# A change to a kernel

A Trainium2 kernel in Tile. Each change is traced through the code before it is run; then its result is given, and at the end why.

## The inputs

From the reference program:

~~~python
D_MODEL = 1024
BATCH = 1
SEQ = 512
DEPTH = 2
N_A = DEPTH // 2
N_B = DEPTH - N_A
N_VRES = max(N_A - 1, 0)
HEAD_DIM = 64
N_HEADS = D_MODEL // HEAD_DIM
D_FF = 4 * D_MODEL
DECAY_LORA = 64
AAA_LORA = 64
MV_LORA = 32
GATE_LORA = 160
Q_BLOCK = 128
N_MOD = 6
NORM_EPS = 1e-6
GN_EPS = 64e-5
L2_EPS = 1e-12
DEPTH_2 = 1
DN_HEADS = 8
DN_HEAD_DIM = 128
DN_WIDTH = DN_HEADS * DN_HEAD_DIM
CONV_K = 5
CHUNK = 64
MLA_HEADS = 8
Q_LORA = 512
KV_LORA = 256
NOPE_DIM = 128
ROPE_DIM = 64
V_DIM = 128
QK_DIM = NOPE_DIM + ROPE_DIM
MLA_WIDTH = MLA_HEADS * V_DIM
ROPE_THETA = 10000.0
N_EXPERTS = 16
CAPACITY_FACTOR = 2
D_EXPERT = 1024
N_BRANCHES = 2
EPS = 1e-6
IN_SPLITS = (3 * DN_WIDTH,
             DN_WIDTH,
             2 * DN_HEADS,
             2 * DN_HEADS,
             Q_LORA,
             KV_LORA,
             ROPE_DIM,
             N_BRANCHES * D_MODEL)
N_IN = sum(IN_SPLITS)
_drawn_inputs = setup_inputs
def setup_inputs(seed=0):
    out = dict(first_inputs(seed))
    for name, value in second_inputs(seed + 1).items():
        if name != "x":
            out[name + "_2"] = value
    return out
def setup_inputs(seed=0):
    import zlib
    import numpy as np
    out = dict(_drawn_inputs(seed))
    spreads = {}
    factors = {'rw_w1': 8.0,
     'rw_w2': 8.0,
     'rw_kk': 5.01,
     'rw_ka': 4.448,
     'rw_lnw': 4.926,
     'rw_lnb': 8.0,
     'kv_norm_g': 8.0,
     'kv_mod_b': 8.0,
     'kv_kg': 8.0,
     'fx_qg': 8.0,
     'final_g': 2.766,
     'b_mod_2': 3.941,
     'g_mix_2': 5.59,
     'a_log_2': 2.767,
     'dn_o_gain_2': 7.481,
     'q_gain_2': 8.0,
     'w_uq_2': 4.487,
     'kv_gain_2': 8.0,
     'g_ffn_2': 4.936}
    for name, (base, spread) in spreads.items():
        noise = np.random.default_rng([zlib.crc32(name.encode()), seed]).standard_normal(out[name].shape)
        drawn = base * np.exp(spread * noise) if base else spread * noise
        out[name] = __import__('jax').numpy.asarray(drawn.astype(out[name].dtype))
    for name, factor in factors.items():
        out[name] = (out[name] * factor).astype(out[name].dtype)
    return out
~~~

## The kernel

This version passes the check below. Parts that the changes do not touch are left out, as marked.

~~~python
import contextlib
import itertools
import numpy as _np
import concourse.bass as bass
import concourse.bacc as _bacc
import concourse.tile as _tile
from concourse import mybir
from concourse.bass_utils import run_bass_kernel_spmd as _run
F32 = mybir.dt.float32
F32R = mybir.dt.float32r
I32 = mybir.dt.int32
AF = mybir.ActivationFunctionType
OP = mybir.AluOpType
# ... lines 14 to 17 left out
T = 512
# ... lines 19 to 31 left out
PR = 1
PRG = 0
NPRE = 2
PPL = 2
PCTX = lambda self: contextlib.nullcontext()
BR = 0
CUT = (0, 4, 6, 8)
# ... lines 39 to 44 stand in the diff
FG = ()
G4 = 3
GA_ = (0, 0, 0, 0, 2, 2, 1, 0)
GB_ = (0, 0, 0, 0, 2, 2, 2, 2)
SK = (0, 0)
# ... lines 50 to 70 left out
def _consts():
# ... lines 72 to 76 left out
    c["gmask"] = _np.concatenate([s < t, s <= t], 1)
    s1 = _np.tile((_np.arange(512) % 64 != 0)[None], (128, 1))
    for nh in (1, 2):
        hs, sl = _np.zeros((128, 2, 32)), _np.zeros((128, 8, nh))
        for hd in range(nh):
            for a in range(2):
                for b in (0, 16):
                    hs[hd * 64:hd * 64 + 128 // nh, a, nh * a + hd + b] = 1
                    for j in range(4):
                        sl[32 * j + nh * a + hd + b, 4 * a + j, hd] = 1
        c[f"hsum{nh}"], c[f"hsel{nh}"] = hs.reshape(128, 64), sl.reshape(128, 8 * nh)
    c["part"] = _np.stack([i % 32 >= 16, _np.where(i % 32 < 16, 1, -1)], 1)
    s2 = _np.concatenate([_np.zeros((128, 384)), _np.where(i[None, :] <= i[:, None], 0.0, -1e30)], 1)
    c["bo2"] = i[:, None] // 64 == _np.arange(2)[None]
    c["modsel"] = (i[:, None] % 32 == i[None, :] % 32) * 1.0
# ... lines 92 to 95 left out
    c["qscale"] = _np.where(i[:, None] % 16 == 0, 128.0 ** -0.5, 1.0)
    c["invf"] = (10000.0 ** (-(i % 32) / 32.0))[:, None]
    rot = _np.zeros((128, 128))
    for m in range(128):
        rot[m + 32 if m % 64 < 32 else m - 32, m] = -1.0 if m % 64 < 32 else 1.0
    c["rot"] = rot
    c["iota64"] = _np.tile(_np.arange(1, 65)[None], (128, 1))
    vals = [1e-6, 64e-5, 4e-6, 1e-12]
    c["eps"] = _np.tile(_np.array(vals)[None], (128, 1))
    out, off, o = [], {}, 0
    for k, v in c.items():
        v = v.astype(_np.float32)
        out.append(v)
        off[k] = (o, v.shape[1])
        o += v.shape[1]
    masks = _np.stack([s1, s2]).astype(_np.float32)
    return _np.ascontiguousarray(_np.concatenate(out, 1)), off, masks
_COLS = [
    ("c", 8), ("c_2", 8), ("mod_b", 96), ("norm_mix_g", 16), ("norm_mlp_g", 16),
    ("rw_mu", 48), ("rw_w0", 8), ("rw_a0", 8), ("rw_kk", 8), ("rw_ka", 8), ("rw_rk", 8),
    ("rw_lnw", 8), ("rw_lnb", 8),
    ("kv_norm_g", 8), ("kv_mod_b", 16), ("final_g", 8), ("b_mod_2", 48), ("g_mix_2", 8),
    ("g_ffn_2", 8), ("conv_w_2", 120), ("g_final_2", 8), ("q_gain_2", 4), ("kv_gain_2", 2),
    ("dn_o_gain_2", 1),
]
_HEADS = [("kv_kg", 64, 2), ("fx_qg", 64, 2), ("kv_fb", 16, 1)]
def _pcols(inp):
    out, off, o = [], {}, 0
    for n, k in _COLS:
        out.append(_np.asarray(inp[n]).reshape(k, 128).T)
        off[n] = o
        o += k
    for n, k, r in _HEADS:
        v = _np.concatenate([_np.asarray(inp[n]).reshape(k)] * r)
        v = _np.concatenate([v, _np.zeros(128 - v.size, v.dtype)])
# ... lines 131 to 133 left out
    return _np.ascontiguousarray(_np.concatenate(out, 1)), off
class K:
    def __init__(self, tc, nc, A, coff, poff):
        self.tc, self.nc, self.A = tc, nc, A
        self.coff, self.poff = coff, poff
# ... lines 139 to 144 stand in the diff
        return f"{s}{self.n}"
    def s(self, dt=F32, shape=None):
        if self.fs:
            return self.fp.tile([128, 512], dt, name=self.nm("f"), tag="f")
        return self.sp.tile([128, 512] if shape is None else shape, dt, name=self.nm("s"), tag="s")
    def psr(self):
        return self.bank("b")
    def ps(self):
        return self.bank("f" if self.fb else "b")
    def cst(self, name):
        o, w = self.coff[name]
        return self.C[:, o:o + w]
    def mask(self, i):
        t = self.wp.tile([128, 512], F32, name=self.nm("mask"), bufs=1)
        self.nc.sync.dma_start(t, self.A["masks"][i])
        return t
    def col(self, name, i=0, n=1):
        o = self.poff[name] + i
        return self.P[:, o:o + n]
    def open_weights(self, wel=2048):
        self.wel = wel
        self.wcm = self.tc.tile_pool(name=self.nm("wp"), bufs=2, side="right", reuse_waits="tile")
        self.wp = self.wcm.__enter__()
    def close_weights(self):
        self.wcm.__exit__(None, None, None)
    def wsplit(self, src, shape, lo_eng=None):
        nc = self.nc
        raw = self.wp.tile(shape, F32, name=self.nm("wr"), tag="wr")
# ... lines 173 to 179 stand in the diff
        (lo_eng or nc.vector).tensor_tensor(lo, raw, hi.bitcast(F32), op=OP.subtract)
        return hi, lo
    def wsplit_slots(self, W):
        nc = self.nc
        out = []
# ... lines 185 to 189 left out
    def split(self, src, hi=None, lo=None, lo_eng=None):
        nc = self.nc
        hi = hi or self.s(F32R)
        lo = lo or self.s(F32R)
        nc.scalar.activation(hi, src, AF.Copy)
        (lo_eng or nc.vector).tensor_tensor(lo, src, hi.bitcast(F32), op=OP.subtract)
        return hi, lo
    def dense_fm(self, W, h, n0, n1, use, kt0=0):
        self.dense_cols(W, h, [[(c, min(128, n1 - c))] for c in range(n0, n1, 128)], use, kt0)
    def dense_cols(self, W, h, tiles, use, kt0=0, pre=(), first=0):
# ... lines 200 to 203 left out
        for n, (m0, m1) in enumerate(zip(m0s, m0s[1:])):
# ... lines 205 to 215 left out
            with self.tc.issue_after(self.hold.ins) if late else contextlib.nullcontext():
                if n < len(pre):
                    hi, lo = pre[n]
                    if not isinstance(hi, list):
                        hi, lo = ([t[:, k] for k in range(nk)] for t in (hi, lo))
                else:
                    hi, lo = self.wsplit([(slice(a, a + w), W[kt0 * 128:(kt0 + nk) * 128, c:c + w].rearrange("(k p) n -> p k n", p=128))
                                          for a, c, w in runs], [128, nk, o])
                    hi, lo = ([t[:, k] for k in range(nk)] for t in (hi, lo))
# ... lines 225 to 236 left out
        self.dense_tmc(W, h, [[(c, 512)] for c in range(n0, n1, 512)], use)
    def dense_tmc(self, W, h, blocks, use):
# ... lines 239 to 241 left out
        for cb, runs in enumerate(blocks):
            pts = [self.ps() for _ in range(4)]
            ks = self.wel // 512
            for k0 in range(0, nk, ks):
                src, o = [], 0
# ... lines 247 to 250 left out
                hi, lo = self.wsplit(src, [128, kn, w])
# ... lines 252 to 260 left out
    def headsum(self, pss, sqs, a, nh):
        for j, sq in enumerate(sqs):
            self.nc.tensor.matmul(pss[32 * j:32 * j + 32], self.cst(f"hsum{nh}")[:, a * 32:a * 32 + 32], sq,
                                  start=(a == 0), stop=(a == 1), skip_group_check=True)
    def spread(self, r, nh):
# ... lines 266 to 271 left out
        sel = []
        for g in range(2):
            t = self.s(F32R)
            nc.vector.tensor_copy(t.rearrange("p (h m) -> p h m", m=m),
                                  self.cst(f"hsel{nh}")[:, g * n:g * n + n].unsqueeze(2).to_broadcast([128, n, m]))
            sel.append(t)
        def get(i):
            o = (i % 4) * 128
            pt = self.ps()
            nc.tensor.matmul(pt, sel[i // 4][:, o:o + 128], rr, start=True, stop=True)
            return pt
        return get
    def mod_setup(self):
        nc = self.nc
        self.crep = {}
        for n in ("c", "c_2"):
            ca = self.cp.tile([128, 8], F32, name=self.nm("ca"))
            nc.scalar.activation(ca, self.col(n, 0, 8), AF.Silu)
            r = self.cp.tile([128, 8, 32], F32, name=self.nm("crep"))
            nc.vector.tensor_copy(r, ca.unsqueeze(2).to_broadcast([128, 8, 32]))
            self.crep[n] = r
    def mod_gen(self, jobs):
        nc = self.nc
        steps = [(job, hb, kh, j) for job in jobs for hb in range(2) for kh in range(2) for j in (0, 2)]
        def load(i):
            (_, W, v, _, _), hb, kh, j = steps[i]
            raw = self.mq.tile([128, 2, 512], F32, name=self.nm("mr"), tag="mr", bufs=4)
            r0, c0 = kh * 512 + j * 128, v * 1024 + hb * 512
            nc.sync.dma_start(raw, W[r0:r0 + 256, c0:c0 + 512].rearrange("(k p) n -> p k n", p=128))
            return raw
        held = [load(i) for i in range(3)]
        for i, ((cn, W, v, bias, out), hb, kh, j) in enumerate(steps):
            if i + 3 < len(steps):
                held.append(load(i + 3))
            raw = held.pop(0)
# ... lines 307 to 310 left out
            for d in range(2):
                q = slice(32 * (j + d), 32 * (j + d) + 32)
                nc.tensor.matmul(pt[q], self.crep[cn][:, kh * 4 + j + d, :], raw[:, d],
                                 start=(kh == 0), stop=(kh == 1), skip_group_check=True)
            if kh and j:
                nc.vector.transpose(tp[:, hb * 16:hb * 16 + 16, :].rearrange("p a b -> p (a b)"), pt)
                if hb:
                    po = self.bank("m")
                    nc.tensor.matmul(po[:, :32], self.cst("modsel"), tp[:, :, 0], start=True, stop=True)
# ... lines 320 to 323 left out
    def mod_vgen(self, jobs):
        nc = self.nc
        steps = [(job, hb, k) for job in jobs for hb in range(2) for k in range(0, 8, 2)]
        def load(i):
            (_, W, v, _, _), hb, k = steps[i]
            raw = self.mq.tile([128, 2, 512], F32, name=self.nm("mr"), tag="mr", bufs=4)
# ... lines 330 to 332 left out
        held = [load(i) for i in range(3)]
        for i, ((cn, W, v, bias, out), hb, k) in enumerate(steps):
            if i + 3 < len(steps):
                held.append(load(i + 3))
            raw = held.pop(0)
# ... lines 338 to 345 left out
            if hb and k == 6:
                pt = self.bank("m")
                a3 = acc.rearrange("p h (m i) -> p (h m) i", i=128)
                for j in range(4):
                    q = slice(32 * j, 32 * j + 32)
                    nc.tensor.matmul(pt[q, 0:256], self.cst("ones")[:, 0:32], a3[:, :, q], start=True, stop=True,
                                     skip_group_check=True)
# ... lines 353 to 363 left out
    def sumsq(self, xT, w=None):
# ... lines 365 to 378 left out
        pt = self.ps()
        for k, t in enumerate(terms):
            nc.tensor.matmul(pt, self.cst("ones"), t, start=(k == 0), stop=(k == len(terms) - 1))
# ... lines 382 to 384 left out
    def rstd_of(self, pt):
        nc = self.nc
        ln = self.s()
        nc.scalar.activation(ln, pt, AF.Ln, scale=1.0 / D, bias=self.cst("eps")[:, 0:1])
        r = self.s()
        nc.scalar.activation(r, ln, AF.Exp, scale=-0.5)
        return r
# ... lines 392 to 399 left out
        nc.scalar.activation(l2, p2, AF.Ln, scale=1.0 / D, bias=e[:, 3:4])
# ... lines 401 to 407 left out
    def norm_mod(self, xT, rstd, G, sh, new=None):
        nc = self.nc
        out, ts, hs = [], [], []
        for k in range(len(xT) + 2):
# ... lines 412 to 415 left out
            if 0 < k <= len(xT):
                j = k - 1
                hi, lo = (new(), new()) if new else (self.s(F32R), self.s(F32R))
# ... lines 419 to 427 left out
            if k > 1:
                j = k - 2
                hi, lo = out[j]
# ... lines 431 to 435 left out
    def mod_pgen(self, job):
        nc = self.nc
        cn, W, v, bias, out = job
        held = []
        for i in range(8):
            r0, c0 = i % 4 * 256, v * 1024 + i // 4 * 512
            raw = self.s(), self.s()
# ... lines 443 to 447 left out
        for i in range(8):
            raw, pt = held.pop(0), pts[i // 4]
# ... lines 450 to 455 left out
        for i, pt in enumerate(pts):
            tp = self.s()
            nc.vector.transpose(tp, pt)
            nc.tensor.matmul(po[:, i * 16:i * 16 + 16], self.cst("modsel"), tp[:, 0:512:32], start=(i == 0), stop=(i == 1),
                             skip_group_check=True)
# ... lines 461 to 464 left out
    def rwkv(self, x_dram, G, sh, gt, xT):
        nc, tc, A = self.nc, self.tc, self.A
        C0 = float(_np.exp(-0.5))
        self.open_weights(1024)
        rstd = self.rstd_fm(xT)
# ... lines 470 to 520 left out
        def decay(p):
            fs = slice(p * 128, p * 128 + 128)
# ... lines 523 to 573 left out
        held = []
# ... lines 575 to 578 left out
        def make_r(p, pt):
# ... lines 580 to 584 left out
            W = self.wp.tile([128, 8, 65], F32, name=self.nm("W"), tag="w65")
# ... lines 586 to 602 left out
            for tt in range(4):
                nc.tensor.matmul(pbon[:, tt * 16 + 2 * p:tt * 16 + 2 * p + 2], prod[:, tt * 128:tt * 128 + 128],
                                 self.cst("bo2"), start=(p == 0 and tt == 0), stop=(p == 7 and tt == 3),
                                 skip_group_check=True)
            self.spare(SR[p % 2])
            v3 = lambda x, hf: x[:, hf * 256:hf * 256 + 256].rearrange("p (c t) -> p c t", t=64)
            for hf in range(2):
# ... lines 610 to 612 left out
                cs = slice(hf * 4, hf * 4 + 4)
# ... lines 614 to 622 left out
        idn = self.cst("ident")
        Y = [[None, None] for tt in range(4)]
        with tc.tile_pool(name="rwb", bufs=2, side="right", reuse_waits="tile") as bp:
# ... lines 626 to 633 left out
            def prepare(hf):
# ... lines 635 to 638 left out
                for p in range(8):
# ... lines 640 to 643 left out
                    for hd in range(2):
                        q = slice(hd * 64, hd * 64 + 64)
                        for ci in range(4):
                            cs = slice(ci * 128, ci * 128 + 128)
# ... lines 648 to 685 left out
                P = bp.tile([128, 32, 32], F32, name=self.nm("P"), tag="p4", bufs=P4)
# ... lines 687 to 730 left out
                st = self.mp.tile([128, 2, 8], F32, name=self.nm("st"), tag="st8", bufs=4)
# ... lines 732 to 743 left out
            GH = []
# ... lines 745 to 866 left out
        for tt in range(2):
# ... lines 868 to 870 left out
        for p in range(8):
# ... lines 872 to 875 left out
            G, H = GH[p]
# ... lines 877 to 891 left out
    def mlp(self, xT, G, sh, gt, up, down, sp, fill, pre=(), prime=None):
        nc = self.nc
        rstd = self.rstd_fm(xT)
# ... lines 895 to 917 left out
        nc.scalar.activation(r, pss, AF.Ln, scale=1.0 / n, bias=self.cst("eps")[:, 0:1])
        nc.scalar.activation(r, r, AF.Exp, scale=-0.5)
        return self.spread(r, 2)
    def attend(self, units, score, finish, ahead=2):
        held = [score(u) for u in units[:ahead]]
# ... lines 923 to 927 left out
    def fox(self, xT, Gkv, shkv, G, sh, gt):
        nc, tc, A = self.nc, self.tc, self.A
# ... lines 930 to 933 left out
        vpm = tc.tile_pool(name="vp", bufs=1, side="right", reuse_waits="tile")
        vp = vpm.__enter__()
        self.open_weights(1024)
        rstd = self.rstd_fm(xT)
# ... lines 938 to 978 left out
        on = self.s()
# ... lines 980 to 1009 left out
        idn = self.cst("ident")
# ... lines 1011 to 1059 left out
            st = self.mp.tile([128, 4], F32, name=self.nm("st"), tag="st", bufs=8)
# ... lines 1061 to 1093 left out
        xT = self.load_x(xd)
# ... lines 1095 to 1121 left out
    def behind(self, by=1000000, slots=True):
        tc = self.tc
        p, fs, fb = tc.cur_priority, self.fs, self.fb
        tc.cur_priority = p + by
        self.fs, self.fb = slots, True
        yield
        self.fs, self.fb = fs, fb
        tc.cur_priority = p
    def run(self, gen):
        for _ in gen:
# ... lines 1132 to 1147 left out
        for i, (W, kt0, nk, tiles, h, use, tm) in enumerate(chunks):
# ... lines 1149 to 1171 left out
    def fm_chunks(self, W, cols, h, use, nk=8, kt0=0, per=1):
# ... lines 1173 to 1176 left out
    def dn_gates(self, pt):
        nc, A = self.nc, self.A
# ... lines 1179 to 1181 left out
        T = lambda n: self.mp.tile([128, 4, 16], F32, name=n, bufs=1)
        B, Gm, w, e, l, sm = (T(n) for n in ("gB", "gG", "gw", "ge", "gl", "gs"))
# ... lines 1184 to 1186 left out
        pt = self.ps()
        for tt in range(4):
            nc.tensor.transpose(pt[:, tt * 32:tt * 32 + 32], t[0:32, tt * 128:tt * 128 + 128], self.cst("ident")[0:32, 0:32])
# ... lines 1190 to 1192 left out
        nc.vector.tensor_scalar(B, B, 0.5, 0.5, op0=OP.mult, op1=OP.add)
        nc.vector.scalar_tensor_tensor(e, Gm, -1.0, Gm, op0=OP.mult, op1=OP.max)
        nc.scalar.activation(e, e, AF.Exp, scale=-1.0)
# ... lines 1196 to 1219 left out
        nc.vector.tensor_tensor(BL, B, EL, op=OP.mult)
        return dict(B=B, G=Gm, EG=EG, ET=ET, nEG=nEG, nB=nB, BL=BL)
    def tri_inverse2(self, bp, UB):
        nc = self.nc
        P = bp.tile([128, 32, 32], F32, name=self.nm("P"), tag="p4", bufs=P4)
# ... lines 1225 to 1269 left out
        H = [slice(0, 64), slice(64, 128)]
        T2 = bp.tile([128, 16, 64], F32, name=self.nm("T2"), tag="p4", bufs=P4)
        W2 = bp.tile([128, 16, 64], F32, name=self.nm("W2"), tag="p4", bufs=P4)
        idn = self.cst("ident")
# ... lines 1274 to 1302 left out
        nc.scalar.activation(y, pt, AF.Identity, scale=cw(2))
# ... lines 1304 to 1307 left out
        nc.scalar.activation(th, y, AF.Tanh, scale=0.5)
        nc.vector.scalar_tensor_tensor(y, th, 1.0, y, op0=OP.add, op1=OP.mult)
        return y
    def dn_group(self, bp, tiles, gi, gs, Zs, out):
        nc = self.nc
        idn = self.cst("ident")
# ... lines 1314 to 1332 left out
        nc.scalar.activation(r, pss, AF.Ln, bias=self.cst("eps")[:, 2:3])
        nc.scalar.activation(r, r, AF.Exp, scale=-0.5)
# ... lines 1335 to 1388 left out
        col = lambda t, c, d, i: t[:, c, d * 8 + 4 * gi + i:d * 8 + 4 * gi + i + 1]
        for st in range(4):
# ... lines 1391 to 1451 left out
        st = self.mp.tile([128, 4, 4], F32, name=self.nm("so"), tag="so", bufs=2)
        rs = self.mp.tile([128, 4, 4], F32, name=self.nm("so"), tag="so", bufs=2)
        for tt in range(4):
# ... lines 1455 to 1458 left out
        nc.scalar.activation(rs, st, AF.Ln, scale=1.0 / 128, bias=self.cst("eps")[:, 0:1])
        nc.scalar.activation(rs, rs, AF.Exp, scale=-0.5)
        hg = self.mp.tile([128, 1], F32, name="hg", bufs=1)
        nc.vector.tensor_scalar(hg, self.col("dn_o_gain_2"), 0.5, None, op0=OP.mult)
        for tt in range(4):
# ... lines 1464 to 1474 left out
    def mixer(self, H, bpm):
        nc, tc, A = self.nc, self.tc, self.A
# ... lines 1477 to 1479 left out
        gpm = tc.tile_pool(name="gp", bufs=NG, side="right", reuse_waits="tile")
        self.gp = gpm.__enter__()
        W = A["w_in_2"]
# ... lines 1483 to 1491 left out
        def use_z(i, pt):
            t = self.s()
            nc.scalar.activation(t, pt, AF.Tanh, scale=0.5)
            nc.vector.scalar_tensor_tensor(t, t, 1.0, pt, op0=OP.add, op1=OP.mult)
            Zs.append(self.keep(t))
        def use_g(i, pt):
            t = self.s()
            nc.scalar.activation(t, pt, AF.Tanh, scale=0.5)
# ... lines 1500 to 1506 left out
            self.run(self.mla_gen(cks, H, ym))
        self.run(self.dn_group(bp, lambda: tA, 0, gs, Zs, yd))
        self.run(self.dn_group(bp, lambda: [self.fetch(t) for t in tB], 1, gs, Zs, yd))
        gpm.__exit__(None, None, None)
        bpm.__exit__(None, None, None)
# ... lines 1512 to 1518 stand in the diff
        def use_o(first):
            def use(m, pt):
                t = self.fetch(Gt[m if first else 8 + m])
                if first:
# ... lines 1523 to 1533 left out
    def rope_tables(self):
        nc = self.nc
        pi = self.s(I32)
        nc.sync.dma_start(pi, self.A["pos"].to_broadcast([128, 512]))
# ... lines 1538 to 1541 left out
        nc.vector.tensor_scalar(k, ang, float(1 / (2 * _np.pi)), big, op0=OP.mult, op1=OP.add)
        nc.vector.tensor_scalar(k, k, -big, None, op0=OP.add)
        two_pi = 2 * _np.pi
# ... lines 1545 to 1552 left out
        sn, cs = self.s(), self.s()
# ... lines 1554 to 1558 left out
    def rope(self, x, cs, sn, rows=128):
        nc = self.nc
        q = slice(0, rows)
        pr = self.ps()
# ... lines 1563 to 1567 left out
    def mla_gen(self, cks, H, out):
        nc, A = self.nc, self.A
        raw, nq, nk = [], [], []
        kr, tb, acc = [None], [None], [None]
        new = lambda dt=F32: self.gp.tile([128, 512], dt, name=self.nm("g"), tag="g")
        def use_c(m, pt):
# ... lines 1574 to 1577 left out
            i, n, dst, gain = (m, 2, nk, "kv_gain_2") if m < 2 else (m - 3, 4, nq, "q_gain_2")
# ... lines 1579 to 1585 left out
            nc.tensor.matmul(acc[0], self.cst("ones"), sq, start=(i == 0), stop=(i == n - 1))
# ... lines 1587 to 1628 left out
        W, wu, wk = A["w_in_2"], A["w_uq_2"], A["w_ukv_2"]
# ... lines 1630 to 1639 left out
        idn = self.cst("ident")
# ... lines 1641 to 1652 left out
        def score(u):
# ... lines 1654 to 1666 left out
            st = self.mp.tile([128, 4], F32, name=self.nm("st"), tag="st", bufs=8)
# ... lines 1668 to 1701 left out
        held = [score(u) for u in units[:MA]]
# ... lines 1703 to 1709 left out
    def route(self, xT, G, sh, meanwhile):
        nc, A = self.nc, self.A
        idn = self.cst("ident")
# ... lines 1713 to 1718 left out
        with self.behind(BR, slots=False):
# ... lines 1720 to 1727 left out
            nc.tensor.matmul(pc[:, 0:16], self.cst("ones"), cb[:, 0], start=True, stop=True)
            nc.vector.tensor_copy(cb[:, 1], pc[:, 0:16])
        p4 = self.psr()
        for k in range(KT):
# ... lines 1732 to 1736 left out
            nc.tensor.matmul(p4[j:j + 32], wg[:, k], xT[k], start=(k < 4), stop=False, skip_group_check=True)
            nc.tensor.matmul(p4[j:j + 32], w1, sq, start=False, stop=(k > 3), skip_group_check=True)
# ... lines 1739 to 1741 left out
        for tt in range(4):
            nc.tensor.matmul(pl[:, tt * 32:tt * 32 + 32], l4[:, tt * 128:tt * 128 + 128], self.cst("modsel")[:, 0:32],
                             start=(tt == 0), stop=(tt == 3), skip_group_check=True)
        rs = self.mp.tile([128, 4], F32, name="rs", bufs=1)
        v = pl[:, 0:128].rearrange("p (t e) -> p t e", e=32)
        nc.scalar.activation(rs, v[:, :, 16], AF.Sqrt, scale=1.0 / D, bias=self.cst("eps")[:, 0:1])
        self.tc.keep_in_program_order(nc.scalar.preload_act_table(AF.Exp))
        nc.vector.reciprocal(rs, rs)
        aff = self.mp.tile([128, 4, 16], F32, name="aff", bufs=1)
        st = self.mp.tile([128, 4, 2], F32, name="rst", bufs=1)
        nc.vector.tensor_tensor(aff, v[:, :, 0:16], rs.unsqueeze(2).to_broadcast([128, 4, 16]), op=OP.mult)
        nc.vector.tensor_tensor(aff, aff, cb[:, 1:2].to_broadcast([128, 4, 16]), op=OP.add)
        nc.vector.tensor_reduce(st[:, :, 0], aff, axis=AX.X, op=OP.max)
        nc.vector.tensor_tensor(aff, aff, st[:, :, 0:1].to_broadcast([128, 4, 16]), op=OP.subtract)
        nc.scalar.activation(aff, aff, AF.Exp)
        nc.vector.tensor_reduce(st[:, :, 1], aff, axis=AX.X, op=OP.add)
        nc.vector.reciprocal(st[:, :, 1], st[:, :, 1])
        nc.vector.tensor_tensor(aff, aff, st[:, :, 1:2].to_broadcast([128, 4, 16]), op=OP.mult)
        q = slice(0, 16)
        pa = self.ps()
# ... lines 1762 to 1785 stand in the diff
        ht = []
        def token_major(rs):
            for tt in range(4):
                row = []
                for b in range(2):
                    pt = self.ps()
                    for j in range(4):
                        nc.tensor.transpose(pt[:, j * 128:j * 128 + 128], xT[4 * b + j][:, tt * 128:tt * 128 + 128], idn)
                    t, hi, lo = self.s(), self.s(F32R), self.s(F32R)
                    nc.scalar.activation(t, pt, AF.Copy, scale=rs[:, tt:tt + 1])
                    nc.scalar.activation(hi, t, AF.Copy)
                    nc.gpsimd.tensor_tensor(lo, t, hi.bitcast(F32), op=OP.subtract)
                    row.append((hi, lo))
                ht.append(row)
        aff, pos = self.route(xT, gain, sh, token_major)
# ... lines 1801 to 1845 stand in the diff
            U = [self.ps() for _ in range(2)]
# ... lines 1847 to 1853 stand in the diff
                            for e in range(2):
# ... lines 1855 to 1866 stand in the diff
                nc.scalar.activation(sg, G[n], AF.Silu)
                nc.vector.tensor_tensor(sg, U[n], sg, op=OP.mult)
                pt = self.ps()
                for j in range(4):
                    nc.tensor.transpose(pt[:, j * 128:j * 128 + 128], sg[:, j * 128:j * 128 + 128], idn)
# ... lines 1872 to 1874 left out
            def down(pt, w, k):
                for i in range(len(w[0])):
                    for e in range(2):
                        q = slice(64 * e, 64 * e + 64)
                        o = ((k + i) % 4) * 128 + 64 * e
                        n = w[e][i].shape[-1]
                        last = nc.tensor.matmul(pt[q, :n], HT[(k + i) // 4][:, o:o + 64], w[e][i], start=(k + i == 0), stop=(k + i == 7),
                                                skip_group_check=True)
                return last
            def add(py, ms):
                n = 128 * len(ms)
                hi, lo = self.s(F32R), self.s(F32R)
                nc.scalar.activation(hi[:, :n], py[:, :n], AF.Copy, scale=gate[:, pr:pr + 1])
                nc.vector.scalar_tensor_tensor(lo[:, :n], py[:, :n], gate[:, pr:pr + 1], hi[:, :n].bitcast(F32), op0=OP.mult, op1=OP.subtract)
                for j, m in enumerate(ms):
                    js = slice(j * 128, j * 128 + 128)
                    pt = self.ps()
                    nc.tensor.matmul(pt, hi[:, js], OT[pr], start=True, stop=False)
                    nc.tensor.matmul(pt, lo[:, js], OT[pr], start=False, stop=True)
                    nc.vector.scalar_tensor_tensor(xT[m], pt, gt[:, m:m + 1], xT[m], op0=OP.mult, op1=OP.add)
            def square(m, add_to=None):
                sq = self.s()
                nc.scalar.activation(sq, xT[m], AF.Square)
                if add_to is not None:
                    nc.vector.tensor_tensor(sq, sq, add_to, op=OP.add)
                return sq
            W = A["w_down_2"]
            if pr < 7:
                Yp = [self.ps() for _ in range(2)]
                for k0 in range(0, 8, 2):
                    w = [load(W, 2 * pr + e, k0) for e in range(2)]
# ... lines 1906 to 1911 stand in the diff
                self.ln_exp()
                pss = self.ps()
                sq = left = None
                for m0, m1 in zip(CUT, CUT[1:]):
                    py, n = self.ps(), 128 * (m1 - m0)
                    kn = min(8, 2048 // n)
                    for k0 in range(0, 8, kn):
                        w = []
                        for e in range(2):
                            t = ring().rearrange("p a n -> p (a n)")[:, :kn * n].rearrange("p (k n) -> p k n", n=n)
                            nc.sync.dma_start(t, W[2 * pr + e, k0 * 128:(k0 + kn) * 128, m0 * 128:m1 * 128].rearrange("(k p) n -> p k n", p=128))
                            w.append([t[:, k] for k in range(kn)])
                        last = down(py, w, k0)
# ... lines 1925 to 1930 left out
                for m in range(m0 - 1, 8):
                    with tc.issue_after(last.ins):
                        nc.tensor.matmul(pss, self.cst("ones"), sq, start=(m < m0), stop=(m == 7))
                    if m < m0:
                        add(*left)
                    if m < 7:
                        sq = square(m + 1)
        return pss
    def begin(self, st, slots=66):
        tc, nc = self.tc, self.nc
        self.cp = st.enter_context(tc.tile_pool(name="cp", bufs=1))
        nC = sum(w for _, w in self.coff.values())
        self.C = self.cp.tile([128, nC], F32, name="C")
        nc.scalar.dma_start(self.C, self.A["C"])
        nP = sum(n for _, n in _COLS) + len(_HEADS)
        self.P = self.cp.tile([128, nP], F32, name="P")
        nc.scalar.dma_start(self.P, self.A["P"])
        self.mp = st.enter_context(tc.tile_pool(name="mp", bufs=1))
        self.dp = st.enter_context(tc.tile_pool(name="dp", bufs=1, space=DRAM))
        self.open_psum(b=5, f=2, m=1)
        self.open_mq()
        self.open_slots(slots)
    def open_mq(self):
        self.mqm = self.tc.tile_pool(name=self.nm("mq"), bufs=1, side="right", reuse_waits="tile")
        self.mq = self.mqm.__enter__()
    def open_psum(self, **bufs):
        self.pb = bufs
        self.ppm = self.tc.tile_pool(name=self.nm("pp"), bufs=1, space=PSUM, reuse_waits="tile")
        self.pp = self.ppm.__enter__()
    def close_psum(self):
        self.ppm.__exit__(None, None, None)
    def bank(self, tag):
        return self.pp.tile([128, 512], F32, name=self.nm("ps" + tag), tag=tag, bufs=self.pb[tag])
    def open_slots(self, slots):
        self.scm = self.tc.tile_pool(name=self.nm("sp"), bufs=slots, reuse_waits="tile")
        self.sp = self.scm.__enter__()
    def close_slots(self):
        self.scm.__exit__(None, None, None)
    def gain(self, g, sc):
        t = self.cp.tile([128, 8], F32, name=self.nm("gain"))
        self.nc.vector.scalar_tensor_tensor(t, sc, 1.0, g, op0=OP.add, op1=OP.mult)
        return t
    def affine(self, v, a, b):
        t = self.cp.tile([128, 8], F32, name=self.nm("aff"))
# ... lines 1975 to 1979 left out
        return next(i for i in reversed(self.nc.cur_bb.bb.instructions) if i.engine == mybir.EngineType.PE)
# ... lines 1981 to 1986 left out
        with self.behind(BY, slots=False), self.tc.issue_after(last):
# ... lines 1988 to 1998 left out
    def program(self, out):
        tc, nc, A, col = self.tc, self.nc, self.A, self.col
        with contextlib.ExitStack() as st:
            self.begin(st, 59)
            self.mod_setup()
            M0, M1, M2 = (self.cp.tile([128, 6, 8], F32, name=n) for n in ("M0", "M1", "M2"))
# ... lines 2005 to 2008 left out
            G = self.gain(col("norm_mix_g", 0, 8), M0[:, 1])
            early = self.mods("c", A["mod_w"][0], m0, (2, 4, 3, 5), M0)
# ... lines 2011 to 2019 left out
            G = self.gain(col("norm_mlp_g", 0, 8), M0[:, 4])
# ... lines 2021 to 2025 left out
            xT = self.mlp(xT, G, M0[:, 3], self.affine(M0[:, 5], 1.0, 1.0), A["mlp_up"][0], A["mlp_down"][0], SM[0], FI[0], prime=ahead)
            self.need(12)
            Gk = self.gain(col("kv_norm_g", 0, 8), MK[:, 1])
            G = self.gain(col("norm_mix_g", 8, 8), M1[:, 1])
            xT = self.fox(xT, Gk, MK[:, 0], G, M1[:, 0], self.affine(M1[:, 2], 1.0, 1.0))
            G = self.gain(col("norm_mlp_g", 8, 8), M1[:, 4])
            xT = self.mlp(xT, G, M1[:, 3], self.affine(M1[:, 5], 1.0, 1.0), A["mlp_up"][1], A["mlp_down"][1], SM[1], FI[2], self.pre)
            self.need(18)
            self.close_weights()
            self.mqm.__exit__(None, None, None)
            self.close_psum()
            self.open_psum(b=3, f=4, m=1)
            fpm = tc.tile_pool(name="fp", bufs=NF, side="right", reuse_waits="tile")
            self.fp = fpm.__enter__()
            self.open_weights(1024)
            bpm = tc.tile_pool(name="dnp", bufs=1, side="right", reuse_waits="tile")
            G = self.gain(col("g_mix_2", 0, 8), M2[:, 1])
            nc.vector.tensor_tensor(G, G, col("final_g", 0, 8), op=OP.mult)
            r1, r2 = self.rstd_twice(xT, col("final_g", 0, 8))
            new = lambda: self.fp.tile([128, 512], F32R, name=self.nm("f"), tag="f")
            h = self.norm_mod(xT, r2, G, M2[:, 0], new)
            r1 = r1()
            for k in range(KT):
                nc.vector.scalar_tensor_tensor(xT[k], xT[k], col("final_g", k), r1, op0=OP.mult, op1=OP.mult)
            xd = self.spill(xT)
            del xT, r1, r2
            H = [h]
            del h
            merged = self.mixer(H, bpm)
            mh = [self.split(t, new(), new(), nc.gpsimd) for t in merged]
            xT = self.load_x(xd)
            gt = self.affine(M2[:, 2], 0.5, 0.0)
            def use_o(m, pt):
                nc.vector.scalar_tensor_tensor(xT[m], pt, gt[:, m:m + 1], xT[m], op0=OP.mult, op1=OP.add)
            self.dense_fm(A["w_out_2"], mh, 0, D, use_o)
# ... lines 2061 to 2075 stand in the diff
        out = []
        for k in range(KT):
            x = self.s()
            self.nc.sync.dma_start(x, ap[k * 128:k * 128 + 128])
            out.append(x)
        return out
_DEV = [
    ("mod_w", "mod_w", None), ("kv_mod_w", "kv_mod_w", None), ("mlp_up", "mlp_up", None), ("mlp_down", "mlp_down", None),
    ("kv_w", "kv_w", None), ("pos", "positions_2", None),
# ... lines 2085 to 2088 left out
def kernel(**inputs):
    arrays = {}
    C, coff, arrays["masks"] = _consts()
    P, poff = _pcols(inputs)
    arrays["C"], arrays["P"] = C, P
    arrays["xT"] = _np.ascontiguousarray(_np.asarray(inputs["x"])[0].T)
    for name, src, i in _DEV:
        a = _np.asarray(inputs[src])
        arrays[name] = _np.ascontiguousarray(a.reshape(1, -1) if i == "row" else a if i is None else a[i])
    nc = _bacc.Bacc("TRN2", target_bir_lowering=False, num_devices=1)
    A, feed = {}, {}
    for n, a in arrays.items():
        nm = f"in_{n}_dram"
        A[n] = nc.dram_tensor(nm, a.shape, mybir.dt.from_np(a.dtype), kind="ExternalInput").ap()
# ... lines 2103 to 2109 left out
~~~

## The check

Each version is built for the chip and then run in the instruction-level simulator with its race detector on. The run must end, and the outputs must be finite and agree with the reference within bounds. A version can fail by a data race, a semaphore race, a deadlock, NaN or inf, wrong values, a read of memory that it has not written, or a refusal by the build. The simulator fills memory that was never written with NaN and refuses most reads of bytes that still belong to an earlier tile. Tile gives a tile its slot at its first write; tiles of one tag take their slots in the order in which the code first writes them, while other ready work may be reordered; a deadlock over slots is found when the kernel is built. The race detector takes semaphore waits and drains, with what follows from them, as order. Queue order serves between TensorE's matmuls and transposes, except in the row-tile case below; on another engine it does not order a compute instruction's write after an earlier compute instruction's read, whatever the distance. It also counts as data races, when nothing orders them, two engines on one PSUM bank and 32-partition quadrant, reads included; two matmuls from different row tiles of one tiling mode into one bank and quadrant; and two Pool instructions in which different Q7 cores both read or both write the same 16 partitions, the cores being counted from each operand's start partition. A wait on an engine's compute instruction covers its earlier compute instructions. Most reads of SBUF or PSUM bytes last written under another tensor's name are refused, padding included.

## Change 1, to the kernel above

~~~diff
--- before.py
+++ after.py
@@ -39,6 +39,10 @@
 LE = (0, 3, 4, 5)
 RR = 14
 GA = 2
+GC = 256
+RE = 5
+SL = 38
+RO = 1
 BU = 0
 FP = (2,)
 FQ = ()
@@ -139,6 +143,7 @@
         self.n = 0
         self.fs = self.fb = False
         self.hold = self.pin = None
+        self.loads = []
         self.nt = 0
     def nm(self, s="t"):
         self.n += 1
@@ -173,7 +178,7 @@
         hi = self.wp.tile(shape, F32R, name=self.nm("wh"), tag="wh")
         lo = self.wp.tile(shape, F32R, name=self.nm("wl"), tag="wl")
         for sl, ap in src:
-            nc.sync.dma_start(raw[:, :, sl], ap)
+            self.loads.append(nc.sync.dma_start(raw[:, :, sl], ap).ins)
         with self.tc.issue_after(self.pin) if self.pin else contextlib.nullcontext():
             nc.scalar.activation(hi, raw, AF.Copy)
         self.pin = None
@@ -1512,7 +1517,7 @@
         self.close_slots()
         self.close_psum()
         self.open_psum(b=8)
-        self.open_slots(38)
+        self.open_slots(SL)
         merged = []
         def ld(ys, new):
             return [self.split(self.fetch(a), new(), new(), nc.gpsimd) for a in ys]
@@ -1762,24 +1767,28 @@
         for tt in range(4):
             nc.tensor.transpose(pa[q, tt * 128:tt * 128 + 128], aff[:, tt], idn)
         wk = self.s()
-        nc.vector.tensor_copy(wk[q], pa[q])
         meanwhile(rs)
         m8 = self.mp.tile([16, 8], F32, name="m8", bufs=1)
-        for _ in range(8):
-            nc.vector.max(m8, wk[q])
-            nc.vector.match_replace(wk[q], m8, wk[q], -1.0)
+        for i in range(8):
+            src = wk if i else pa
+            nc.vector.max(m8, src[q])
+            nc.vector.match_replace(wk[q], m8, src[q], -1.0)
         sel, cnt = self.s(), self.s()
         on = self.s()
         nc.gpsimd.memset(on[q], 1.0)
         nc.vector.tensor_scalar(sel[q], wk[q], 0.0, None, op0=OP.is_lt)
         nc.vector.tensor_tensor_scan(cnt[q], on[q], sel[q], 0.0, op0=OP.mult, op1=OP.add)
-        nc.vector.tensor_tensor(cnt[q], cnt[q], sel[q], op=OP.mult)
-        pp = self.ps()
-        for tt in range(4):
-            nc.tensor.transpose(pp[:, tt * 16:tt * 16 + 16], cnt[q, tt * 128:tt * 128 + 128], idn[q, q])
-        pos = self.mp.tile([128, 4, 16], F32, name="pos", bufs=1)
-        nc.vector.tensor_copy(pos, pp[:, 0:64].rearrange("p (t e) -> p t e", e=16))
-        return aff, pos
+        pos = [self.mp.tile([128, 4, 16], F32, name=f"pos{i}", bufs=1) for i in range(2)]
+        for t, a in zip((sel, cnt), pos):
+            pp = self.ps()
+            for tt in range(4):
+                nc.tensor.transpose(pp[:, tt * 16:tt * 16 + 16], t[q, tt * 128:tt * 128 + 128], idn[q, q])
+            v = pp[:, 0:64].rearrange("p (t e) -> p t e", e=16)
+            if t is sel:
+                nc.scalar.activation(a, v, AF.Copy)
+            else:
+                nc.vector.tensor_tensor(a, v, pos[0], op=OP.mult)
+        return aff, pos[1]
     def experts(self, ring, xT, gain, sh, gt):
         nc, tc, A = self.nc, self.tc, self.A
         idn = self.cst("ident")
@@ -1801,45 +1810,65 @@
         iot = self.cst("iota64")
         XE, OH = [[None] * 8 for _ in range(2)], [[None] * 4 for _ in range(2)]
         OT = [None] * 8
-        def hots(g):
+        def hots(g, es):
+            n = len(es)
             for tt in range(4):
-                OH[g][tt] = self.s(F32R)
-                nc.vector.tensor_tensor(OH[g][tt].rearrange("p (e s) -> p e s", s=64),
-                                        pos[:, tt, 8 * g:8 * g + 8].unsqueeze(2).to_broadcast([128, 8, 64]),
-                                        iot.unsqueeze(1).to_broadcast([128, 8, 64]), op=OP.is_equal)
-        def gather(g, fs):
+                if es[0] == 0:
+                    OH[g][tt] = self.s(F32R)
+                nc.vector.tensor_tensor(OH[g][tt].rearrange("p (e s) -> p e s", s=64)[:, es[0]:es[-1] + 1],
+                                        pos[:, tt, 8 * g + es[0]:8 * g + es[-1] + 1].unsqueeze(2).to_broadcast([128, n, 64]),
+                                        iot.unsqueeze(1).to_broadcast([128, n, 64]), op=OP.is_equal)
+        def gather(g, fs, cs=slice(0, 512)):
             for f in fs:
-                pt = self.ps()
+                pt = self.ps()[:, cs]
                 for tt in range(4):
                     hi, lo = ht[tt][f // 4]
                     fs = slice((f % 4) * 128, (f % 4) * 128 + 128)
-                    nc.tensor.matmul(pt, hi[:, fs], OH[g][tt], start=(tt == 0), stop=False)
-                    nc.tensor.matmul(pt, lo[:, fs], OH[g][tt], start=False, stop=(tt == 3))
-                XE[g][f] = self.s()
-                nc.scalar.activation(XE[g][f], pt, AF.Identity, scale=gain[:, f:f + 1], bias=sh[:, f:f + 1])
+                    nc.tensor.matmul(pt, hi[:, fs], OH[g][tt][:, cs], start=(tt == 0), stop=False)
+                    nc.tensor.matmul(pt, lo[:, fs], OH[g][tt][:, cs], start=False, stop=(tt == 3))
+                if cs.start == 0:
+                    XE[g][f] = self.s()
+                nc.scalar.activation(XE[g][f][:, cs], pt, AF.Identity, scale=gain[:, f:f + 1], bias=sh[:, f:f + 1])
         gate = self.mp.tile([128, 8], F32, name="gate", bufs=1)
         def load(W, e, k0):
             w = ring()
-            nc.sync.dma_start(w, W[e, k0 * 128:k0 * 128 + 256].rearrange("(k p) n -> p k n", p=128))
+            with tc.issue_after(between.pop(0)) if between else contextlib.nullcontext():
+                nc.sync.dma_start(w, W[e, k0 * 128:k0 * 128 + 256].rearrange("(k p) n -> p k n", p=128))
             return w
+        between = self.loads[-8:][RO:][:RE]
         def slots(g):
-            pg = self.ps()
             for j in range(4):
                 cs = slice(j * 128, j * 128 + 128)
                 pr = 4 * g + j
-                for tt in range(4):
-                    nc.tensor.matmul(pg[:, j * 16:j * 16 + 16], OH[g][tt][:, cs].bitcast(F32), aff[:, tt],
-                                     start=(j == 0 and tt == 0), stop=(tt == 3), skip_group_check=True)
-                pt = self.ps()
+                pt, pg = self.ps(), self.ps()
                 for tt in range(4):
                     nc.tensor.transpose(pt[:, tt * 128:tt * 128 + 128], OH[g][tt][:, cs].bitcast(F32), idn)
+                for tt in range(4):
+                    nc.tensor.matmul(pg[:, 0:16], OH[g][tt][:, cs].bitcast(F32), aff[:, tt], start=(tt == 0), stop=(tt == 3))
                 OT[pr] = self.s(F32R)
                 nc.scalar.activation(OT[pr], pt, AF.Copy)
-            nc.vector.tensor_copy(gate[0:64, 4 * g:4 * g + 4], pg[0:64, 8 * g:8 * g + 64:18])
-            nc.vector.tensor_copy(gate[64:128, 4 * g:4 * g + 4], pg[64:128, 8 * g + 1:8 * g + 64:18])
-            OH[g] = None
-        hots(0)
-        gather(0, range(GA))
+                for e in range(2):
+                    q = slice(64 * e, 64 * e + 64)
+                    nc.vector.tensor_copy(gate[q, pr:pr + 1], pg[q, 2 * pr + e:2 * pr + e + 1])
+                yield
+        def rest():
+            hots(0, range(GC // 64, 8))
+            yield from slots(0)
+            for f in range(8):
+                gather(0, [f], slice(GC, 512))
+                yield
+            OH[0] = None
+            hots(1, range(8))
+            for f in range(8):
+                gather(1, [f])
+                yield
+            del ht[:]
+            yield from slots(1)
+            OH[1] = None
+        pieces = rest()
+        hots(0, range(GC // 64))
+        early = slice(0, GC)
+        gather(0, range(GA), early)
         for pr in range(8):
             g, co = pr // 4, (pr % 4) * 128
             G = [self.ps() for _ in range(2)]
@@ -1847,7 +1876,7 @@
             for W, B in ((A["w_gate_2"], G), (A["w_up_2"], U)):
                 for k0 in range(0, 8, 2):
                     if pr == 0 and B is G and k0 + GA < 8:
-                        gather(0, range(k0 + GA, k0 + GA + 2))
+                        gather(0, range(k0 + GA, k0 + GA + 2), early)
                     w = [load(W, 2 * pr + e, k0) for e in range(2)]
                     for k in range(2):
                         for n in range(2):
@@ -1855,12 +1884,8 @@
                                 q = slice(64 * e, 64 * e + 64)
                                 nc.tensor.matmul(B[n][q], XE[g][k0 + k][:, co + 64 * e:co + 64 * e + 64], w[e][:, k, n * 512:n * 512 + 512],
                                                  start=(k0 + k == 0), stop=(k0 + k == 7), skip_group_check=True)
-            if pr in (0, 2):
-                slots(pr // 2)
-            if pr == 1:
-                hots(1)
-                gather(1, range(8))
-                del ht[:]
+                    if pr or B is U:
+                        next(pieces, None)
             HT = []
             for n in range(2):
                 sg = self.s()
@@ -1906,6 +1931,7 @@
                     for k in range(2):
                         for n in range(2):
                             down(Yp[n], [[x[:, k, n * 512:n * 512 + 512]] for x in w], k0 + k)
+                    next(pieces, None)
                 for n in range(2):
                     add(Yp[n], range(4 * n, 4 * n + 4))
             else:
@@ -2061,15 +2087,17 @@
             del mh
             self.close_weights()
             fpm.__exit__(None, None, None)
-            ringm = tc.tile_pool(name="ring", bufs=RR, side="right", reuse_waits="tile")
-            rg = ringm.__enter__()
-            ring = lambda: rg.tile([128, 2, 1024], F32, name=self.nm("rg"), tag="rg")
+            rms = [tc.tile_pool(name=f"ring{i}", bufs=n, side="right", reuse_waits="tile") for i, n in enumerate((RR - RE, RE)) if n]
+            rgs = [m.__enter__() for m in rms]
+            pools = itertools.cycle([rgs[-1]] * RE + [rgs[0]] * (RR - RE))
+            ring = lambda: next(pools).tile([128, 2, 1024], F32, name=self.nm("rg"), tag="rg")
             G = self.gain(col("g_ffn_2", 0, 8), M2[:, 4])
             rstd = self.rstd_of(self.experts(ring, xT, G, M2[:, 3], M2[:, 5]))
             for k in range(KT):
                 nc.vector.scalar_tensor_tensor(xT[k], xT[k], col("g_final_2", k), rstd, op0=OP.mult, op1=OP.mult)
                 nc.sync.dma_start(out[k * 128:k * 128 + 128], xT[k])
-            ringm.__exit__(None, None, None)
+            for m in rms[::-1]:
+                m.__exit__(None, None, None)
             self.close_slots()
             self.close_psum()
     def load_x(self, ap):
~~~

### Trace

1. The diff, hunk by hunk.
   - Constants GC=256, RE=5, SL=38 and RO=1 are added.
   - `self.loads` collects the raw weight DMAs of `wsplit`.
   - `open_slots(38)` becomes `open_slots(SL)`.
   - `route` loses the copy of `pa` into `wk`. Its first max and match_replace read PSUM. The masking product moves after the transposes, into `pos0` and `pos1`.
   - `hots` and `gather` gain expert and column ranges. `slots` becomes a generator with one `pg` bank per pair. `rest()` deals pieces out through `next(pieces, None)`.
   - The first ring loads are put behind earlier loads.
   - The ring is split into pools of 9 and 5 buffers.

2. Constants and slots: SL equals the literal it replaces, so the size of that pool does not move.

3. `self.loads.append(nc.sync.dma_start(raw[:, :, sl], ap).ins)`. `.ins` is used the same way in `last.ins` and `self.hold.ins`, and `self.loads = []` stands in the constructor. `loads[-8:][1:][:5]` takes up to five DMAs on the sync queue, the last of them from `w_out_2`. A ring DMA is on that same queue, so `issue_after` adds an edge from a later instruction to an earlier one. Could this close a cycle? The earlier load depends only on weight slots released by still earlier splits and matmuls, and never on a ring tile. No cycle forms. `between` is assigned before the first call of `load`, so the closure finds it.

4. `route`, first trip. `src = pa`: `max(m8, pa[q])`, then `match_replace(wk[q], m8, pa[q], -1.0)`. Who writes `pa[q]`? Four transposes fill partitions 0 to 15, columns 0 to 511, so all bytes read are written. Is a PSUM operand legal here? The Trainium skill's PSUM page allows VectorE one tensor input from PSUM; `m8` is in SBUF, and so is the output. Trip 1 to trip 7 read `wk[q]`, written in full by trip 0. `wk` takes its slot at that write, after `meanwhile`, so it occupies nothing earlier.

5. `pa` now stays live through `meanwhile(rs)`, which takes eight more banks in turn out of 8. Each of those is released by its scalar copy, and `pa` by the two vector reads, which need nothing of `meanwhile`. One bank held leaves seven; no wait cycle.

6. `pos`. For `sel`, four transposes fill `pp[:, 0:64]`, and the scalar copy writes `pos[0]`. For `cnt`, the vector product reads `v` (PSUM) and `pos[0]` (SBUF), one PSUM input. Transposing the 0/1 mask and the count separately and multiplying gives the former product. The names `pos0` and `pos1` are distinct, as the `gB`…`gs` tiles of `dn_gates` are. Who reads `pos[0]` later? Nobody; `pos[1]` is returned whole.

7. Partial `OH` and `XE`. `hots(0, range(4))` makes the four tiles and writes columns 0 to 255. `gather(0, …, early)` reads exactly 0 to 255 and fills `XE[0][f][:, 0:256]`. Pair 0 uses columns 0 to 127 and pair 1 uses 128 to 255. Does pair 2 (256 to 383) find its columns written? Counting `next`: pair 0 calls four in the up loop and four in the down loop, so 8; pair 1 calls eight and four, so 20. Pieces 1 to 4 are `slots(0)`, 5 to 12 the second halves of `XE[0]`, 13 to 20 `gather(1)`, 21 to 24 `slots(1)`. Piece 12 falls in pair 1, before pair 2. The whole of `XE[1]` is traced by call 20, ahead of pair 4.

8. The second half of `OH[0]` is written at the start of piece 1 by `hots(0, range(4, 8))`, where `es[0]` is 4, so the tiles are kept. `slots(0)` with j=2 and 3 reads it after that. `gather` shadows `fs`, but the loop already holds its iterator. For `cs.start` 256 the existing `XE` tile is extended. Shapes: `pt` is `[128,256]`, `OH` slice 256 wide, output 256 wide; they agree.

9. `slots`: old gate column was `16j + 8g + 2j + e` inside a shared bank; now `pg[q, 2*pr+e]` with pr=4g+j, which is 8g+2j+e within 16 columns. Pair 0 gives 0 and 1, pair 5 gives 10 and 11, pair 7 gives 14 and 15. Each `pg` has its own bank and one group, `start` at tt=0 only, so no zero region cuts into another sum. `OT[0]` and gate column 0 exist after piece 1, before `add` of pair 0; `OT[7]` after piece 24, in pair 2.

10. Banks: G and U hold four of 8; one piece takes at most two (`pt`, `pg`). In the down loop two `Yp` are held plus two. The total stays at 6 or under, and each piece is drained by scalar or vector work that needs no later bank.

11. S slots. Live at the end of `slots(0)`: xT 8, ht 16, OH 4, XE[0] 8, OT 4, that is 40 against 38. The passing code writes the same 40 before its `OH[g] = None`, and 48 at `gather(1)`. So the printed lines do not give the true capacity or residence here; lines 1523 to 1533 of the mixer, left out, come between the opening and its use. New is that HT, `sg` and the `hi`/`lo` of `add` now overlap this span, about two to five more tiles. Whether that overruns a limit cannot be formed from the print, and it stays a possible deadlock in the build.

12. Ring pools: 9 + 5 = 14 buffers of 8 KiB, as before. `cycle` gives five from `rgs[-1]` and nine from `rgs[0]`, then repeats, so each pool rotates as the single ring did. The exits go in reverse, as a stack asks. The final pair's `ring()` uses the same tiles.

13. Weighing. The indices, first writes, banks and ordering all close. The riskiest new access is pair 2's read of `XE[0]` columns 256 and up; it closes on piece 12 being traced in pair 1 by `next(pieces, None)`. What remains open is slot pressure from the interleaving, which would show as a deadlock at build. The forecast is a pass with that reservation.

Verdict before the run: it passes the check (chance of passing: 69 in 100).

### Result

The version deadlocked.

~~~text
DeadlockException: Deadlock detected!
Tile s3901_19667 (needed by I-19668, InstActivation from kernel.py::1849) is waiting for a slot of tag 's' of pool 'sp3617' (bufs=38); all of that tag's slots are held by s3762_18955, s3763_18957, s3764_18959, s3765_18961, s3766_18963, s3767_18965, s3768_18967, s3769_18969, s3820_19321, s3821_19322, s3824_19332, s3825_19333, s3828_19343, s3829_19344, s3832_19354, s3833_19355, s3836_19365, s3837_19366, s3840_19376, s3841_19377, s3844_19387, s3845_19388, s3848_19398, s3849_19399, s3855_19441, s3856_19443, s3857_19445, s3858_19447, s3860_19458, s3862_19469, s3868_19484, s3870_19495, s3874_19518,  [cut]
Tile rg3952_19917 (needed by I-19918, InstDMACopy from kernel.py::1836) is waiting for a slot of tag 'rg' of pool 'ring1' (bufs=5); all of that tag's slots are held by rg3915_19719, rg3916_19721, rg3918_19741, rg3949_19895, rg3950_19897.
Tile rg3956_19941 (needed by I-19942, InstDMACopy from kernel.py::1836) is waiting for a slot of tag 'rg' of pool 'ring0' (bufs=9); all of that tag's slots are held by rg3919_19743, rg3921_19763, rg3922_19765, rg3924_19785, rg3925_19787, rg3943_19851, rg3944_19853, rg3946_19873, rg3947_19875.
If the tiles on a line above must be live at the same time, raise bufs= for their tag or give some of them another tag.
  line 2133, in kernel: with _tile.TileContext(nc) as tc:
~~~

## Trying a fix

Step 11 leaves slot pressure open. The first line's waiter, s3901, is `OT[2]` of `slots(0)`. Its cut holder list fits xT 8, `ht` 16, `OH[0]` 4, `XE[0]` 8, `OT[0]` and `OT[1]`: 38 of 38. Formerly `slots(0)` was the last reader of `OH[0]`; transposes for j=2 and 3 ran into banks, and four slots came free. Now `rest()` lets the second-half gathers read `OH[0]` later, behind `sg` and HT, which queue after `OT[2]`. The ring0 and ring1 lines follow: their holders are loads whose matmuls come later. A repair must make `slots(0)` last again, yet finish `OT[0]` before pair 0's `add`. Gathering two f per piece in the up loop and running `slots(0)` in the down loop does both without more SBUF.

~~~diff
--- before.py
+++ after.py
@@ -1854,8 +1854,8 @@
         def rest():
             hots(0, range(GC // 64, 8))
+            for f in range(0, 8, 2):
+                gather(0, [f, f + 1], slice(GC, 512))
+                yield
             yield from slots(0)
-            for f in range(8):
-                gather(0, [f], slice(GC, 512))
-                yield
             OH[0] = None
             hots(1, range(8))
~~~

The late gathers need no new slot. At 36 live, HT makes 38; its two releases admit `OT[0]` and `OT[1]`, and `OH[0]`'s four admit the rest. Pair 1 starts at 35: three `OH[1]` tiles fit, and the fourth relies on `ht` tiles freed by partial gathers, as in the passing kernel. Banks stay within 8, and pieces total 20. The left-out HT lines and a hidden fault are the remaining risk; a pass is likelier. Chance of passing: 80 in 100.

The patched version passed the check.

The run confirms that the build completes at `SL` 38 with `slots(0)` after the late gathers; the patched version was not run on a chip. The patch cures the fault and gives up some of the dealing: late gathers come two to a piece, all in pair 0's up loop instead of running on into pair 1, and there are 20 pieces instead of 24. `slots(1)` already came last for `OH[1]`. "A repair must make `slots(0)` last again" is too strong: the message itself offers more `bufs=`.

## Why change 1 failed

The deciding rule is the check's: tiles of one tag are first written in code order, so a read that frees a slot cannot run ahead of a waiting tile if it depends on a later tile of that tag. Before the change the gather was complete when `slots` ran, and its transposes and `pg` matmuls needed no `s` slot, so `OH[0]` could be released while `OT` tiles still waited. In the change the late gathers read only tiles already written, but their banks are first written after those of the `sg` transposes, and `sg` takes its `s` slot after `OT[2]`.

On a chip. The build stops while the instructions are being ordered, so no program exists and nothing reaches a chip.

The trace in hindsight. Step 11 went wrong. It counted 40 against 38 correctly, then set the excess aside: "The passing code writes the same 40 before its `OH[g] = None`". It assumed that equal totals mean equal release order and pointed to unprinted lines, though all five groups are in the printed code. Asking who reads `OH[0]` last would have shown it: formerly `slots(0)` itself, in the change pieces 5 to 12, after four `OT` writes. Its "48 at `gather(1)`" still counts `OT[0]`, which the `add` of pair 0 read last; without it the sum is 47.

Step 10 is misleading in "drained by scalar or vector work that needs no later bank": the activation that drains into `OT[2]` needs an `s` slot that only later gathers can free, and their banks come later in order. Step 13's "first writes, banks and ordering all close" is false for the same reason, and it called slot pressure open yet forecast a pass. Step 5 is too strong in "which need nothing of `meanwhile`": the first `match_replace` writes `wk`, whose `s` slot comes after those of `meanwhile` in order, though with seven banks left this closes no cycle.

The piece counts in step 7 and the gate columns in step 9 recount correctly. The tiles of `sg`, `HT` and `add` that step 11 named do belong to the cycle, by their place in the order: they queue after `OT[2]`, and late gathers come behind them. Their number alone is no fault, since the patched version builds with the same 38 slots.

To carry over. When a change moves a tile's last reader behind new tiles of the same tag, recount the live tiles at each new write and ask whether the reads that free a slot can run before it. An equal total in the earlier order proves nothing.
